# A change to a kernel

A Trainium2 kernel in raw Bass for eight cores. Each change is traced through the code before it is run; then its result is given, and at the end why.

## The inputs

From the reference program:

~~~python
D_MODEL = 1024
BATCH = 8
SEQ = 8192
DEPTH = 2
DEC_BATCH = 8
DEC_SEQ = 4096
PAST_LEN = 128
ATT_GROUPS = ((128, 1), (512, 4), (2048, 16))
ATT_HEADS = 8
ATT_HEAD_DIM = 64
ATT_GROUP_WIDTH = ATT_HEADS * ATT_HEAD_DIM
ATT_QKV_WIDTH = len(ATT_GROUPS) * 3 * ATT_GROUP_WIDTH
ROPE_DIM = ATT_HEAD_DIM // 4
ROPE_THETA = 500000.0
MLSTM_HEADS = 4
MLSTM_QK_DIM = D_MODEL // (2 * MLSTM_HEADS)
MLSTM_V_DIM = D_MODEL // MLSTM_HEADS
MLSTM_CHUNK = 128
MLSTM_IN_WIDTH = 2 * MLSTM_HEADS * MLSTM_QK_DIM + 2 * MLSTM_HEADS * MLSTM_V_DIM + 4 * MLSTM_HEADS
FFN_HIDDEN = int(math.ceil(8 * D_MODEL / 3 / 256)) * 256
N_MIXERS = 2
RMS_EPS = 1e-6
kernel_name = "hybrid_dilated_attn_mlstm_encoder"
def setup_inputs(seed: int = 0) -> dict:
    key = jax.random.key(seed)
    ks = iter(jax.random.split(key, 40))
    nrm = lambda shape, s=1.0: s * jax.random.normal(next(ks), shape, jnp.float32)
    dense = lambda fi, fo, s=1.0: nrm((fi, fo), s * fi ** -0.5)
    gain = lambda n: 1.0 + nrm((n,), 0.02)
    H = MLSTM_HEADS
    b_gates = jnp.concatenate([nrm((H,), 0.1), 3.0 + nrm((H,), 0.5), nrm((H,), 0.1), 3.0 + nrm((H,), 0.5)])
    return {
        "x_prompt": nrm((BATCH, SEQ, D_MODEL)),
        "x_sample": nrm((DEC_BATCH, DEC_SEQ, D_MODEL)),
        "c_prompt": nrm((BATCH, D_MODEL)),
        "c_sample": nrm((DEC_BATCH, D_MODEL)),
        "l0_ada_w": dense(D_MODEL, 6 * D_MODEL, 0.5),
        "l0_ada_b": nrm((6 * D_MODEL,), 0.02),
        "l0_norm1": gain(D_MODEL),
        "l0_attn_w_qkv": dense(D_MODEL, ATT_QKV_WIDTH),
        "l0_attn_w_o": dense(ATT_GROUP_WIDTH, D_MODEL),
        "l0_norm2": gain(D_MODEL),
        "l0_ffn_w_gu": dense(D_MODEL, 2 * FFN_HIDDEN),
        "l0_ffn_w_down": dense(FFN_HIDDEN, D_MODEL),
        "l1_ada_w": dense(D_MODEL, 6 * D_MODEL, 0.5),
        "l1_ada_b": nrm((6 * D_MODEL,), 0.02),
        "l1_norm1": gain(D_MODEL),
        "l1_mlstm_w_in": dense(D_MODEL, MLSTM_IN_WIDTH),
        "l1_mlstm_b_gates": b_gates,
        "l1_mlstm_head_norm": gain(MLSTM_HEADS * MLSTM_V_DIM),
        "l1_mlstm_w_out": dense(MLSTM_HEADS * MLSTM_V_DIM, D_MODEL),
        "l1_norm2": gain(D_MODEL),
        "l1_ffn_w_gu": dense(D_MODEL, 2 * FFN_HIDDEN),
        "l1_ffn_w_down": dense(FFN_HIDDEN, D_MODEL),
        "final_norm": gain(D_MODEL),
    }
~~~

## The kernel

This version passes the check below. Parts that the changes do not touch are left out, as marked.

~~~python
import numpy as np
from contextlib import ExitStack
import concourse.bass as bass
import concourse.mybir as mybir
from concourse.bass_utils import run_bass_kernel_spmd
F32 = mybir.dt.float32
BF16 = mybir.dt.bfloat16
AF = mybir.ActivationFunctionType
ALU = mybir.AluOpType
D = 1024
NK = 8
TT = 512
# ... lines 13 to 17 left out
class Dep:
    __slots__ = ("w", "r", "tw", "we", "tr", "pend", "const")
    def __init__(self):
        self.const = False
        self.w = None
        self.r = {}
        self.tw = 0.0
        self.we = None
        self.tr = {}
        self.pend = []
class V:
    __slots__ = ("ap", "dep")
    def __init__(self, ap, dep):
        self.ap = ap
        self.dep = dep
class Tile(Dep):
    __slots__ = ("h",)
    def __init__(self, h):
        super().__init__()
        self.h = h
# ... lines 38 to 57 left out
class Rec:
    __slots__ = ("eng", "go", "reads", "writes", "dur", "done", "deps")
    def __init__(self, eng, go, reads, writes, dur):
        self.eng = eng
        self.go = go
        self.reads = reads
        self.writes = writes
        self.dur = dur
        self.done = False
        self.deps = list(dict.fromkeys(reads + writes))
LAT = 0.15
class Prog:
    CE = ("pe", "act", "dve", "pool")
    ALLE = ("pe", "act", "dve", "pool", "sp")
    def __init__(self, nc):
        self.nc = nc
        self.es = ExitStack()
        self.esem = {e: self.es.enter_context(nc.semaphore("c_" + e)) for e in self.CE}
        self.cnt = {e: 0 for e in self.CE}
        self.ring = {}
        self.rpos = {}
        self.ruse = {}
        for q, n in (("sp", 28), ("pool", 20), ("act", 2)):
            self.ring[q] = [self.es.enter_context(nc.semaphore(f"d_{q}{i}")) for i in range(n)]
            self.rpos[q] = 0
            for s_ in self.ring[q]:
                self.ruse[s_] = 0
        self.seen = {e: {} for e in self.ALLE}
        self.stream = {e: [] for e in self.ALLE}
        self.nops = 0
        self.vt = {e: 0.0 for e in self.ALLE}
        self.vdma = 0.0
        self.lazy = []
# ... lines 91 to 153 left out
    def run(self, threads):
# ... lines 155 to 215 left out
    def _waits(self, eng, reads, writes, is_dma):
        need = {}
        def add(tok):
# ... lines 219 to 233 left out
        for k, v_ in need.items():
# ... lines 235 to 237 left out
            waits.append((k, v_))
# ... lines 239 to 254 left out
    def _op(self, eng, fn, reads, writes, dur):
# ... lines 256 to 262 left out
        self.stream[eng].append((waits, fn, self.esem[eng], 1))
        self.nops += 1
    def dma(self, q, out, in_, more=(), turn=False, after=(), gates=()):
        reads = [d for d in (in_.dep, *more) if not d.const]
        writes = [out.dep, *gates]
        dur = 0.55 if q == "pool" else 0.1
        after = list(after)
        self.later(q, lambda: self._dma(q, out, in_, reads, writes, dur, turn, after), reads, writes + after, dur)
    def _dma(self, q, out, in_, reads, writes, dur, turn, after):
        t = self._start(q, reads, writes + after) + dur
        self.vt[q] = t
        nb = _n(out) * _ap(out).shape[0] * (2 if _half(out) else 4)
# ... lines 275 to 281 left out
        if use > 0 and self.seen[q].get(sem, 0) < 16 * use:
            self.seen[q][sem] = 16 * use
            waits.append((sem, 16 * use))
# ... lines 285 to 288 left out
        if turn:
            self.stream[q].append((waits, lambda e: e.dma_start_transpose(out=oap, in_=iap), sem, 16))
        else:
            self.stream[q].append((waits, lambda e: e.dma_start(out=oap, in_=iap), sem, 16))
        self.nops += 1
    def barrier(self):
# ... lines 295 to 300 left out
        for e in self.ALLE:
            waits = []
            for k, v_ in toks:
                if self.seen[e].get(k, 0) < v_:
                    self.seen[e][k] = v_
                    waits.append((k, v_))
            if waits:
                self.stream[e].append((waits, None, None, 0))
# ... lines 309 to 337 left out
    def tt(self, eng, out, in0, in1, op, also=()):
        o, a, b = out.ap, in0.ap, in1.ap
        self.op(eng, lambda e: e.tensor_tensor(out=o, in0=a, in1=b, op=op), [in0, in1] + list(also), [out],
                self.cost(eng, out, in0, in1))
# ... lines 342 to 374 left out
        def fn(e, items=items):
# ... lines 376 to 380 left out
        for o, l, r, st, sp_ in items:
# ... lines 382 to 386 left out
        def fn(e, items=items):
# ... lines 388 to 392 left out
class Phase:
    def __init__(self, P, name):
        self.P = P
        self.nc = P.nc
        self.name = name
        self.es = ExitStack()
        self.n = 0
    def __enter__(self):
        return self
    def sb(self, shape, dt):
        self.n += 1
        h = self.es.enter_context(self.nc.sbuf_tensor(f"{self.name}_s{self.n}", list(shape), dt))
        return Tile(h)
    def ps(self, shape, dt=F32):
# ... lines 407 to 415 left out
class Parts:
    def __init__(self, h, n):
        self.h = h
        self.deps = [Dep() for _ in range(n)]
class Carve:
    def __init__(self, t, o=0):
        self.h = t.h
        self.o = o
    def sb(self, shape, dt):
        n = (2 if dt == F32 else 1)
        for k in shape[1:]:
            n *= k
        ap = self.h[0:shape[0], self.o:self.o + n]
        self.o += (n + 31) // 32 * 32
        assert self.o <= self.h.shape[1]
        if dt == F32:
            ap = ap.bitcast(F32)
        if len(shape) == 3:
            ap = ap.rearrange("p (a b) -> p a b", a=shape[1])
        return Tile(ap)
class Ring:
    def __init__(self, items):
        self.items = items
        self.i = 0
    def peek(self):
        return self.items[self.i % len(self.items)]
    def next(self):
        x = self.items[self.i % len(self.items)]
        self.i = (self.i + 1) % len(self.items)
        return x
# ... lines 446 to 472 left out
def build(S0, S1):
    nc = bass.Bass("TRN2", target_bir_lowering=False)
    T = S0 + S1
    NT = T // TT
    NJ = T // 128
    SEG = ((0, S0), (S0, S1))
    def seg_of_row(r0):
        return 0 if r0 < S0 else 1
    def din(name, shape, dt=F32):
        return nc.dram_tensor(name, list(shape), dt, kind="ExternalInput").ap()
    def dscr(name, shape, dt):
        return nc.dram_tensor(name, list(shape), dt, kind="Internal").ap()
# ... lines 485 to 500 left out
    wout_d = din("wout", [D, D])
    yp = nc.dram_tensor("yp", [S0, D], F32, kind="ExternalOutput").ap()
    ys = nc.dram_tensor("ys", [S1, D], F32, kind="ExternalOutput").ap()
    MOD = [dscr(f"MOD{l}", [2, 6 * D], F32) for l in range(2)]
    XA = dscr("XA", [T, D], F32)
    XB = dscr("XB", [T, D], F32)
    QKV = [dscr(f"QKV{g}", [T, 1544], BF16) for g in range(3)]
    OG = [dscr(f"OG{g}", [T, 520], F32) for g in range(3)]
# ... lines 509 to 514 stand in the diff
    HF = dscr("HF", [T, D], F32)
    dIN = Dep()
    dIN.const = True
    dMOD = [[Dep() for _ in range(12)] for _ in range(2)]
    dQ = [[Dep() for _ in range(NJ)] for _ in range(3)]
    P = Prog(nc)
# ... lines 521 to 529 left out
    def load_w(ph, wd, ncols, nk=NK, c0=0, k0=0):
        tiles = []
        for k in range(k0, k0 + nk):
            t = ph.sb([128, ncols], BF16)
            P.dma("pool", t[:], V(wd[k * 128:(k + 1) * 128, c0:c0 + ncols], dIN))
            tiles.append(t)
        return tiles
    def bcast(ap, n):
        return ap.unsqueeze(2).to_broadcast([128, ap.shape[1], n])
    def load_row(t, l, s, which):
        for hf in range(2):
            P.dma("sp", t[:, hf * 512:(hf + 1) * 512],
                  V(MOD[l][s:s + 1, which * D + hf * 512: which * D + (hf + 1) * 512].to_broadcast([128, 512]),
                    dMOD[l][which * 2 + hf]))
    def load_vrow(t, idx):
        P.dma("sp", t[:], V(vrow_d[0:1, idx * D:(idx + 1) * D].to_broadcast([128, D]), dIN))
    class Ada:
        def __init__(self, ph, aw_tiles, prow_tiles):
            self.aw = Ring(aw_tiles)
            self.prow = Ring(prow_tiles)
            self.br = Ring([ph.sb([2, 256], F32) for _ in range(2)])
            self.gr = Ring([ph.sb([2, 256], F32) for _ in range(2)])
            self.mr = Ring([ph.sb([2, 256], F32)])
        def load(self, l, cb):
            aap, adep = self.aw.next()
            br, gr = self.br.next(), self.gr.next()
            which = cb // 4
            P.dma("sp", V(aap, adep), V(adaw_d[l][:, cb * 256:(cb + 1) * 256].rearrange("(k p) f -> p k f", p=128), dIN))
            o = 5 * D + 6 * D * l + cb * 256
            P.dma("sp", br[:], V(vrow_d[:, o:o + 256], dIN))
            if which in (1, 4):
                o = (2 * l + (which == 4)) * D + (cb % 4) * 256
                P.dma("sp", gr[:], V(vrow_d[:, o:o + 256], dIN))
            return aap, adep, br, gr
        def gen(self, l, cbs):
            nxt = self.load(l, cbs[0])
            for i, cb in enumerate(cbs):
                aap, adep, br, gr = nxt
                if i + 1 < len(cbs):
                    nxt = self.load(l, cbs[i + 1])
                pr = self.prow.next()
                mr = self.mr.next()
                pap = pr.h[0:2, 0:256]
                for k0 in range(0, 8, 2):
                    yield [adep, sc], [pr]
                    P.mm([(pap, sc.h[:, k, :], aap[:, k, :], k == 0, k == 7) for k in range(k0, k0 + 2)], [adep, sc], [pr])
                P.tt("dve", mr[:], V(pap, pr), br[:], ALU.add)
                if cb // 4 in (1, 4):
                    P.stt(mr[:], mr[:], 1.0, gr[:], ALU.add, ALU.mult)
                P.dma("pool", V(MOD[l][:, cb * 256:(cb + 1) * 256], dMOD[l][cb // 2]), mr[:])
    class Norm:
        def __init__(self, ph, rstd, nx=3, nh=2, ntmp=2):
            self.x_r = Ring([ph.sb([128, D], F32) for _ in range(nx)])
            self.tmp_r = Ring([ph.sb([128, D], F32) for _ in range(ntmp)])
            self.h_r = Ring([ph.sb([128, D], BF16) for _ in range(nh)])
            self.ss_r = Ring([ph.sb([128, 2], F32) for _ in range(4)])
            self.a = ph.sb([128, D], F32)
            self.sh = ph.sb([128, D], F32)
            self.rstd = rstd
# ... lines 589 to 608 left out
    class ResAdd:
        def __init__(self, ring):
            self.t_r = ring
# ... lines 612 to 640 left out
    class A2:
        def __init__(self, ph, s_, o, pc, nb, npe=3):
            self.pc, self.nb = pc, nb
            self.v_r = Ring([Parts(ph.sb([128, pc + 1, 520], BF16).h, 3) for _ in range(nb)])
            self.qT_r = Ring([ph.sb([128, 4, pc * 128], BF16) for _ in range(nb)])
            self.kT_r = Ring([Parts(ph.sb([128, 4, (pc + 1) * 128], BF16).h, 3) for _ in range(nb)])
            self.pe_r = Ring([ph.sb([128, 4, 256], BF16) for _ in range(npe)])
            self.pt_r = Ring([ph.sb([128, 8, 256], BF16) for _ in range(4)])
            self.os_r = Ring([ph.sb([128, 2, 260], F32) for _ in range(2)])
            self.s_, self.o = Ring(s_), Ring(o)
            self.ctx = {}
# ... lines 652 to 654 left out
        def deps(self, g, r0, n, d):
            return dQ[g][r0 // 128:(r0 + d * (n - 1)) // 128 + 1]
        def issue_loads(self, pc):
# ... lines 658 to 661 left out
            NQT = L // 128
            qT, kT, v = self.qT_r.next(), self.kT_r.next(), self.v_r.next()
# ... lines 664 to 667 left out
            def kv(r, n, i, u, half):
# ... lines 669 to 690 left out
        def threads(self, pieces, made=None, more=None):
            self.nprep = self.nsc = self.npv = 0
            self.free = set()
            self.pts = {}
            self.n = len(pieces)
            return [self.pv(pieces), self.score(pieces), self.prep(pieces, made, more)]
        def prep(self, pieces, made, more):
            for i, pc in enumerate(pieces):
                yield lambda: self.npv >= i - self.nb + 1
                if made is not None:
                    s, g, p, n0, nq = pc
                    soff, S = SEG[s]
                    d = GROUPS[g][1]
                    last = soff + p + d * min(128 * (n0 + nq) + 63, S // d - 1)
                    yield lambda: made(last) or not more()
                    if not more():
                        self.n = i
                        return
                self.issue_loads(pc)
                self.nprep = i + 1
        def score(self, pieces):
            G_ = 0
            for i, pc in enumerate(pieces):
# ... lines 714 to 717 left out
                v, qT, kT, nq, NQT = self.ctx[pc]
                for u in range(nq + 1):
# ... lines 720 to 729 left out
                    for q in range(2):
                        yield kT.deps + [qT], [self.s_]
                        sx = self.s_.next()
                        items = []
                        for ci in range(2):
                            c = 2 * q + ci
                            for hh in range(2):
                                pr = slice(hh * 64, (hh + 1) * 64)
# ... lines 738 to 747 left out
        def pv(self, pieces):
            for i, pc in enumerate(pieces):
# ... lines 750 to 755 left out
                v, qT, kT, nq, NQT = self.ctx[pc]
                for n in range(nq):
                    yield lambda: (i, n + 1) in self.pts
                    osb = self.os_r.next()
                    two = [self.pts[i, n], self.pts[i, n + 1]]
                    for hv in range(2):
                        yield [two[0][0], two[1][0]] + v.deps, [self.o]
                        o = self.o.next()
                        items = []
# ... lines 765 to 785 left out
    wo_t, wout_t = [], []
    def mem_gu(l, q, mem):
        wgq[l][q] = [mem.sb([128, 2, (JQ[q + 1] - JQ[q]) * 128], BF16) for _ in range(NK)]
    def load_gu(l, q, old=()):
# ... lines 790 to 794 left out
    with Phase(P, "a") as ph:
# ... lines 796 to 800 left out
        nm = Norm(ph, "exp", nx=2, ntmp=1)
# ... lines 802 to 805 left out
        sps = ph.ps([128, 2, 512], F32)
        qk_r = Ring([[ph.ps([128, 512], F32) for _ in range(2)]])
        v_r = Ring([ph.ps([128, 512], F32)])
        ops_ = ph.ps([128, 512], F32)
        a2 = A2(ph, [sps, ph.ps([128, 2, 512], F32)], [ops_], 4, 2)
        cv = Carve(pre)
        awt = []
        for _ in range(2):
            t = cv.sb([128, 8, 256], F32)
# ... lines 815 to 823 stand in the diff
        for st in st_r.items:
            P.memset("pool", V(st.h[:, 1024:1544].rearrange("p (h c) -> p h c", c=65)[:, :, 64:65], st.deps[2]), 1.0)
        xs = {}
        ctx = {}
        def ld(t):
            x = nm.x_r.next()
            cs = cs_r.next()
            P.dma("sp", x[:], V(xin[t * 128:(t + 1) * 128, :], dIN))
            P.dma("sp", cs[:], V(rope_d[t * 128:(t + 1) * 128, :], dIN))
            xs[t] = (x, cs)
        cnt = {"prep": 0, "main": 0, "ada": 0}
        def prep():
            for t in range(NJ):
                yield lambda: cnt["main"] >= t - 1
                if t not in xs:
                    ld(t)
                if t + 1 < NJ:
                    ld(t + 1)
                x, cs = xs.pop(t)
                if t * 128 in (0, S0):
                    nm.rows(0, 0, seg_of_row(t * 128))
                hT = hT_r.next()
                ctx[t] = (hT, cs)
                nm.go(x, hT.h[:], hT)
                cnt["prep"] = t + 1
        def main():
            for t in range(NJ):
# ... lines 851 to 854 left out
                for g in range(3):
                    qk = qk_r.next()
                    vv = v_r.next()
                    st = st_r.next()
# ... lines 859 to 873 left out
                    for c, e, op in ((0, 8, ALU.subtract), (8, 0, ALU.add)):
                        P.tt("dve", V(o4[:, :, :, c:c + 8], st.deps[0]), V(a4[:, :, :, c:c + 8], ra_),
                             V(b4[:, :, :, e:e + 8], rb_), op, also=[st.deps[1]])
# ... lines 877 to 880 left out
                    P.copy("act", V(st.h[:, 1024:1544].rearrange("p (h c) -> p h c", c=65)[:, :, 0:64], st.deps[2]),
                           V(vv.h[:].rearrange("p (h c) -> p h c", c=64), vv))
                    P.dma("pool", V(QKV[g][t * 128:(t + 1) * 128, :], dQ[g][t]), V(st.h[:], st.deps[0]), st.deps[1:])
                cnt["main"] = t + 1
# ... lines 885 to 890 stand in the diff
            yield lambda: cnt["ada"] >= 1
            yield from prep()
        pieces = all_pieces()
        def attend():
            yield lambda: cnt["ada"] == 2 and cnt["main"] >= 4
            cnt["att"] = 1
            old = [t for _, t in awt]
            cv = Carve(pre)
            for k in range(4):
                t = cv.sb([128, D], BF16)
                P.dma("pool", t[:], V(wo_d[k * 128:(k + 1) * 128, :], dIN), after=old)
                wo_t.append(t)
            mem_gu(0, 0, cv)
            load_gu(0, 0, old)
        cnt["att"] = 0
        P.run([prep_after(), ada_all(), attend(),
               *a2.threads(pieces, lambda r: cnt["att"] and cnt["main"] > r // 128, lambda: cnt["main"] < NJ), main()])
# ... lines 908 to 910 left out
    def f1_phase(l, reg):
        fa = l == 0
        nkc = 4 if fa else 8
        XI = xin if fa else XB
        wdt = None
        with Phase(P, f"f1_{l}") as ph:
            wot = wo_t if fa else wout_t
# ... lines 918 to 929 stand in the diff
                mem_gu(l, q, mems[q])
            gt1 = (ph if fa else cpre).sb([128, D], F32)
# ... lines 932 to 939 stand in the diff
            if fa:
                og_r = Ring([[ph.sb([128, 520], F32) for _ in range(3)] for _ in range(1)])
                rd_r = Ring([ph.sb([128, 8], F32) for _ in range(2)])
                a2 = A2(Carve(reg), [ph.ps([128, 2, 512], F32)], [ph.ps([128, 512], F32)], 2, 2, 2)
                sides = a2.threads(split(pieces, 2), lambda r: cnt["h"] >= 4, lambda: True)
                tord = list(range(NT))
            else:
                hng = cpre.sb([128, D], F32)
                P.dma("sp", hng[:], V(hn_d, dIN))
                P.ts("dve", hng[:], hng[:], 0.5, ALU.mult)
                og_r = Ring([[ph.sb([128, D], F32) for _ in range(2)] for _ in range(1)])
                s4_r = Ring([ph.sb([128, 8], F32) for _ in range(2)])
                chain = Chain(ph, Ring([ph.ps([128, 4, 128], F32)]), Ring([ph.ps([128, 1, 512], F32)]),
# ... lines 953 to 971 stand in the diff
                    if b not in gate:
                        gate[b] = Dep()
                        more, gates = dOG[b], [gate[b]]
                    else:
                        more = [gate[b]]
                for t_, src in zip(og, OG if fa else (HF, SO)):
# ... lines 978 to 984 stand in the diff
                rd = rd_r.next()
                a3 = og[0].h[:].rearrange("p (h c) -> p h c", c=65)
                P.recip(V(rd.h[:].unsqueeze(2), rd), V(a3[:, :, 64:65], og[0]))
                P.tt("dve", V(ytm.h[:].rearrange("p (h c) -> p h c", c=64), ytm), V(a3[:, :, 0:64], og[0]),
# ... lines 989 to 998 stand in the diff
                P.stt(so[:], so[:], 1.0, hng[:], ALU.add, ALU.mult)
                P.ts("dve", s4[:, 0:4], s4[:, 0:4], 1.0 / 256, ALU.mult, EPS, ALU.add)
                P.tt("pool", s4[:, 4:8], s4[:, 0:4], V(nhalf.h[:].to_broadcast([128, 4]), nhalf), ALU.pow)
                for h in range(4):
                    hs_ = slice(h * 256, (h + 1) * 256)
# ... lines 1004 to 1030 stand in the diff
                        for c0 in range(0, nkc, 4):
                            if c0:
                                yield [yT] + wot, [pso]
                            P.mm([(pso.h[:], yT.h[:, c, :], wot[c].h[:, hf * 512:(hf + 1) * 512],
                                   c == 0, c == nkc - 1) for c in range(c0, c0 + 4)], [yT] + wot, [pso])
                        t = nm.tmp_r.next()
                        cols = slice(hf * 512, (hf + 1) * 512)
                        P.tt("dve", t[:, cols], pso[:], gt1[:, cols], ALU.mult)
                        P.tt("dve", x[:, cols], x[:, cols], t[:, cols], ALU.add)
                    P.dma("pool", V(XA[j * 128:(j + 1) * 128, :], Dep()), x[:])
                    hx[n] = x
                    cnt["r"] = n + 1
            def norm():
                for n in range(NJ):
                    j = jord[n]
                    tt, jj = j // 4, j % 4
                    yield lambda: cnt["r"] > n and cnt["main"] >= n // 4 - 1
                    s = seg_of_row(j * 128)
                    if n == 0 or s != seg_of_row(jord[n - 1] * 128):
                        nm.rows(l, 1, s)
                    if n % 4 == 0:
                        ctx[tt] = hT_r.next()
                    hT = ctx[tt]
                    nm.go(hx.pop(n), hT.h[:, :, jj * 128:(jj + 1) * 128], hT.deps[jj])
                    cnt["h"] = n + 1
            def unit(tt, jf):
# ... lines 1057 to 1064 left out
                for o in (0, 1):
# ... lines 1066 to 1073 left out
                    if o == 0:
                        if easy:
                            P.act(sa[:], dst[:], AF.Silu)
                        else:
                            P.act(sa[:], dst[:], AF.Tanh, scale=0.5)
                            P.stt(sa[:], sa[:], 1.0, dst[:], ALU.add, ALU.mult)
# ... lines 1080 to 1084 left out
                P.dma("pool", V(MT[jf * 128:(jf + 1) * 128, tt * TT:(tt + 1) * TT], Dep()), mt[:])
            def main():
                for i in range(0, NT):
                    if i == 0:
                        for q in range(4):
                            for e in range(2):
                                yield lambda: cnt["h"] >= 4 * e + 4
                                for jf in range(JQ[q], JQ[q + 1]):
                                    yield from unit(tord[e], jf)
                                if q == 3:
                                    cnt["main"] = e + 1
                    elif i > 1:
                        yield lambda: cnt["h"] >= 4 * i + 4
                        for jf in range(NJF):
                            yield from unit(tord[i], jf)
                        cnt["main"] = i + 1
            def down():
                yield lambda: a2.npv >= a2.n
                cv = Carve(reg)
                old = a2.all_deps()
                for k in range(NJF):
                    t = cv.sb([128, D], BF16)
                    P.dma("pool", t[:], V(wdn_d[l][k * 128:(k + 1) * 128, :], dIN), after=old)
                    wdt.append(t)
# ... lines 1109 to 1115 stand in the diff
            cnt["r"] = 0
            wdt = []
            if fa:
# ... lines 1119 to 1125 stand in the diff
            many = 1
            if len(wdt) < NJF:
                k0 = len(wdt)
                many = 3
                wdt = wdt + load_w(Carve(reg, k0 * D), wdn_d[l], D, nk=NJF - k0, k0=k0)
            mT_r = Ring([Parts(ph.sb([128, NJF, TT], BF16).h, 4) for _ in range(2)])
            nx = 3 if last else 4
            x_r = Ring([ph.sb([128, D], F32) for _ in range(nx)])
# ... lines 1134 to 1137 left out
            threads = [] if extra is None else [extra(ph, cnt)]
            if not last:
                nm = Norm(ph, "pow", nx=0, nh=2, ntmp=0)
# ... lines 1141 to 1157 left out
            def post(j, x):
# ... lines 1159 to 1164 left out
                r0 = j * 128
# ... lines 1166 to 1201 left out
            def main():
# ... lines 1203 to 1228 left out
    def ada1(ph, cnt):
        aw = [ph.sb([128, 8, 256], F32) for _ in range(2)]
        ada = Ada(ph, [(t.h[:], t) for t in aw], [ph.ps([128, 512], F32)])
# ... lines 1232 to 1236 left out
    class Held:
        def __init__(self, q, k, v, kT, gd, deps):
            self.q, self.k, self.v, self.kT, self.gd = q, k, v, kT, gd
            self.qd, self.kd, self.vd, self.kTd, self.gdd = deps
        def g(self, c0, c1):
            return V(self.gd[:, c0:c1], self.gdd)
    class Chain:
        def __init__(self, ph, s_, u_, c_, hp):
            self.hp = hp
            self.chat = [ph.sb([128, 257], F32) for _ in range(4)]
            self.cbf = [ph.sb([128, 257], BF16) for _ in range(4)]
            self.at_r = Ring([ph.sb([128, 4, 128], BF16) for _ in range(2)])
            self.u_r = Ring([ph.sb([128, 4, 257], F32) for _ in range(2)])
# ... lines 1250 to 1264 stand in the diff
            for dr, s in jobs:
# ... lines 1266 to 1288 stand in the diff
                yield [x.kTd, x.qd], [self.s_]
                sp_ = self.s_.next()
                P.mm([(sp_.h[:, h, :], x.kT[:, h, :], x.q[:, h, :], True, True) for h in range(4)], [x.kTd, x.qd], [sp_])
                at = self.at_r.next()
                msk = m01.h[:, c[0] * 128:(c[0] + 1) * 128].unsqueeze(1).to_broadcast([128, 4, 128])
                P.tt("dve", at[:], sp_[:], V(msk, m01), ALU.mult)
# ... lines 1295 to 1305 stand in the diff
                        P.memset("pool", self.cbf[h][:], 0.0)
                at = self.ats.pop(n)
                x = self.held.pop(n)
                us = self.u_r.next()
                rr = self.rr_r.next()
                for p_ in range(4 // hp):
                    rd = [at, x.vd, x.qd] + self.cbf[hp * p_:hp * p_ + hp]
                    yield [x.kd, x.vd], [self.c_]
                    pc = self.c_.next()
                    P.mm([(pc.h[:, b, 0:257], x.k[:, (hp * p_ + b) * 128:(hp * p_ + b + 1) * 128],
# ... lines 1316 to 1326 left out
                    items = []
                    for b in range(hp):
                        h = hp * p_ + b
                        va = x.v[:, h * 257:(h + 1) * 257]
                        items.append((pu.h[:, b, 0:257], at.h[:, h, :], va, True, False))
                        items.append((pu.h[:, b, 0:257], x.q[:, h, :], self.cbf[h].h[:], False, True))
                    P.mm(items, rd, [pu])
                    P.copy("act", us[:, hp * p_:hp * p_ + hp, :], pu[:, :, 0:257])
                    for b in range(hp):
                        h = hp * p_ + b
                        P.act(self.cbf[h][:], self.chat[h][:], AF.Copy, scale=x.g(8 + dr * 4 + h, 9 + dr * 4 + h))
                P.act(V(rr.h[:, 0:4].unsqueeze(2), rr), us[:, :, 256:257], AF.Abs)
# ... lines 1339 to 1350 stand in the diff
        cpre = Carve(pre)
        wi = [cpre.sb([128, 3088], BF16) for _ in range(5)] + [ph.sb([128, 3088], BF16) for _ in range(3)]
        def load_wi():
            for k in range(NK):
                P.dma("pool", wi[k][:], V(win_d[k * 128:(k + 1) * 128, :], dIN))
        f2_phase(0, False, ada1, wdt0, load_wi)
        uneg = ph.sb([128, 384], F32)
        P.dma("pool", uneg[:], V(uneg_d, dIN))
# ... lines 1359 to 1369 left out
        gd_r = Ring([ph.sb([128, 4, 16], F32) for _ in range(3)])
        mmr = Ring([ph.ps([128, 512], F32) for _ in range(3)])
        s_r = Ring([ph.ps([128, 4, 128], F32)])
        u_r = Ring([ph.ps([128, 2, 512], F32)])
        c_r = Ring([ph.ps([128, 2, 512], F32)])
        for kv in kv_r.items:
            P.memset("pool", V(kv.h[:, 1024:2052].rearrange("p (h c) -> p h c", c=257)[:, :, 256:257], kv.deps[2]), 1.0)
# ... lines 1377 to 1383 stand in the diff
                hT = hT_r.next()
                for jj in range(0, 4, 2):
                    P.dma("sp", hT[:, jj:jj + 2], V(HT[4 * tt + jj:4 * tt + jj + 2].rearrange("j p (k t) -> p j k t", k=NK), dIN))
                ctx[tt] = hT
        def main():
            for tt in range(NT):
                yield lambda: tt in ctx and ch.nu >= 4 * tt - 6
                hT = ctx.pop(tt)
                gt, ll, aa, ea, gd = gt_r.next(), ll_r.next(), a_r.next(), ea_r.next(), gd_r.next()
# ... lines 1393 to 1408 left out
                    P.mm([(t.h[:], lhs(k), rhs(k), False, k == NK - 1) for k in range(4, 8)], [hT] + wi, [t])
                    return t
                qs = q_r.next()
# ... lines 1412 to 1418 stand in the diff
                P.mm([(pbv[:, 0], uneg.h[:, 0:128], ll.h[:, :, 0:4], True, True),
                      (pbv[:, 1], uneg.h[:, 128:256], ll.h[:, :, 4:8], True, True),
                      (pbv[:, 2], uneg.h[:, 256:384], ll.h[:, :, 0:4], True, True),
# ... lines 1422 to 1426 left out
                for dd in range(2):
                    P.tt("dve", aa[:, :, dd * 4:dd * 4 + 4], V(gi[:, dd, :, 0, :], gt), V(pbv[:, dd], pbs), ALU.subtract)
# ... lines 1429 to 1435 stand in the diff
                    yield lambda: ch.nu >= n - NB + 1
                    kv = kv_r.next()
                    kT = kT_r.next()
                    pk = yield from mm8(lambda k: hT.h[:, j, k, :], lambda k: wi[k].h[:, 512:1024])
                    for dd in range(2):
                        P.stt(V(kv.h[:, dd * 512:(dd + 1) * 512].rearrange("p (h c) -> p h c", h=4), kv.deps[dd]),
                              V(pk.h[:].rearrange("p (h c) -> p h c", h=4), pk), KS,
                              V(bcast(ea.h[:, j, dd * 4:dd * 4 + 4], 128), ea), ALU.mult, ALU.mult)
                        if dd == 0:
                            P.dma("sp", kT[:], V(kv.h[:, 0:512], kv.deps[0]), turn=True)
                    for b in range(2):
# ... lines 1447 to 1453 stand in the diff
                    for b in range(2):
                        po = yield from mm8(lambda k: hT.h[:, j, k, :], lambda k: wi[k].h[:, 2048 + b * 512:2560 + b * 512])
                        P.copy("act", so[:, b * 512:(b + 1) * 512], po[:])
                    P.dma("pool", V(SO[r0:r0 + 128, :], Dep()), so[:])
# ... lines 1458 to 1466 stand in the diff
    P.flush()
    return nc, P
_CACHE = {}
def make_in_maps(inp, S0, S1, cores):
    c = host_consts()
    rope = np.concatenate([rope_table(S0), rope_table(S1)], axis=0)
# ... lines 1473 to 1489 left out
    for i in cores:
        xp = np.asarray(inp["x_prompt"][i], np.float32)[:S0]
        xs = np.asarray(inp["x_sample"][i], np.float32)[:S1]
# ... lines 1493 to 1500 left out
def kernel(**inputs):
    S0, S1 = 8192, 4096
# ... lines 1503 to 1511 left out
~~~

## The check

Each version is built for the chip and then run in the instruction-level simulator with its race detector on. The run must end, and the outputs must be finite and agree with the reference within bounds. A version can fail by a data race, a semaphore race, a deadlock, NaN or inf, wrong values, a read of memory that it has not written, or a refusal by the build. The simulator fills memory that was never written with NaN and refuses most reads of bytes that still belong to an earlier tile. The race detector takes semaphore waits and drains, with what follows from them, as order. Queue order serves between TensorE's matmuls and transposes, except in the row-tile case below; on another engine it does not order a compute instruction's write after an earlier compute instruction's read, whatever the distance. It also counts as data races, when nothing orders them, two engines on one PSUM bank and 32-partition quadrant, reads included; two matmuls from different row tiles of one tiling mode into one bank and quadrant; and two Pool instructions in which different Q7 cores both read or both write the same 16 partitions, the cores being counted from each operand's start partition. A wait on an engine's compute instruction covers its earlier compute instructions. Most reads of SBUF or PSUM bytes last written under another tensor's name are refused, padding included.

## Change 1, to the kernel above

~~~diff
--- before.py
+++ after.py
@@ -509,6 +509,8 @@
     MT = dscr("MT", [FFN, T], BF16)
     QT1 = dscr("QT1", [512, T], BF16)
     KV1 = dscr("KV1", [T, 1540], BF16)
+    ST = dscr("ST", [128, 1028], F32)
+    SB = dscr("SB", [128, 1028], BF16)
     HT = dscr("HT", [NJ, 128, D], BF16)
     SO = dscr("SO", [T, D], F32)
     GD = dscr("GD", [T, 16], F32)
@@ -815,9 +817,10 @@
             awt.append((t.h, t))
         ada = Ada(ph, awt, [ops_])
         g0 = ada.gen(0, list(range(8)))
-        for g in range(3):
+        def load_qkv(g):
             for k in range(NK):
                 P.dma("pool", wq[g][k][:], V(wqkv_d[k * 128:(k + 1) * 128, g * 1536:(g + 1) * 1536], dIN))
+        load_qkv(0)
         P.dma("pool", amask[:], V(amask_d, dIN))
         P.dma("pool", m01[:], V(m01_d, dIN))
         P.dma("pool", bgt[:], V(bg_d, dIN))
@@ -885,6 +888,8 @@
         def ada_all():
             yield from g0
             cnt["ada"] = 1
+            load_qkv(1)
+            load_qkv(2)
             yield from ada.gen(0, list(range(8, 24)))
             cnt["ada"] = 2
         def prep_after():
@@ -918,12 +923,7 @@
             if fa:
                 mems = [None, ph, ph, ph]
             else:
-                cv = Carve(reg)
                 cpre = Carve(pre)
-                for k in range(nkc):
-                    t = cv.sb([128, D], BF16)
-                    P.dma("pool", t[:], V(wout_d[k * 128:(k + 1) * 128, :], dIN))
-                    wot.append(t)
                 mems = [None, cpre, ph, ph]
             nm = Norm(ph, "pow", nx=2, nh=2, ntmp=1)
             for q in range(1, 4):
@@ -932,8 +932,9 @@
             hT_r = Ring([Parts(ph.sb([128, NK, TT], BF16).h, 4) for _ in range(2)])
             sa_r = Ring([ph.sb([128, TT], F32) for _ in range(2 if fa else 1)])
             mt_r = Ring([ph.sb([128, TT], BF16) for _ in range(3)])
-            yT_r = Ring([ph.sb([128, nkc, 128], BF16) for _ in range(2 if fa else 1)])
-            ytm_r = Ring([ph.sb([128, nkc * 128], BF16) for _ in range(1)])
+            two = (ph, ph if fa else Carve(reg, 8 * D))
+            yT_r = Ring([m.sb([128, nkc, 128], BF16) for m in two])
+            ytm_r = Ring([m.sb([128, nkc * 128], BF16) for m in two])
             ab_r = Ring([ph.ps([128, TT], F32) for _ in range(4)])
             pso_r = Ring([ph.ps([128, 512], F32)])
             cnt = {"y": 0, "h": 0, "main": 0}
@@ -953,19 +954,19 @@
                               Ring([ph.ps([128, 1, 512], F32)]), 1)
                 chain.rings(ph, 3)
                 chain.room = lambda n: cnt["y"] >= n - 1
-                sides = chain.threads([(1, 0), (1, 1)], True)
+                chain.save(False)
+                sides = chain.threads([(1, 0), (1, 1)], True, HEAD)
                 tord = list(range(S0 // TT - 1, -1, -1)) + list(range(NT - 1, S0 // TT - 1, -1))
             jord = [tt * 4 + jj for tt in tord for jj in (range(4) if fa else range(3, -1, -1))]
             xs = {}
+            yts = {}
             hx = {}
             ctx = {}
             gate = {}
             def ld(n):
                 j = jord[n]
-                x = nm.x_r.next()
                 og = og_r.next()
                 r = slice(j * 128, (j + 1) * 128)
-                P.dma("sp", x[:], V(XI[r, :], dIN))
                 more, gates = (), ()
                 if fa:
                     b = blk_of(j * 128)
@@ -978,7 +979,7 @@
                     P.dma("sp", t_[:], V(src[r, :], dIN), more, gates=gates)
                     if gates:
                         more, gates = [gate[b]], ()
-                xs[n] = (x, og)
+                xs[n] = og
             def mix_a(og, ytm, n):
                 P.tt("dve", og[0][:], og[0][:], og[1][:], ALU.add)
                 P.tt("dve", og[0][:], og[0][:], og[2][:], ALU.add)
@@ -989,10 +990,10 @@
                      V(bcast(rd.h[:], 64), rd), ALU.mult)
             def mix_b(og, ytm, n):
                 hf, so = og
-                hb = chain.outs.pop(n)
                 s4 = s4_r.next()
                 h4 = hf.h[:].rearrange("p (h c) -> p h c", h=4)
-                P.tt("dve", V(h4, hf), V(h4, hf), hb[:, :, 0:256], ALU.add)
+                if n >= HEAD:
+                    P.tt("dve", V(h4, hf), V(h4, hf), chain.outs.pop(n)[:, :, 0:256], ALU.add)
                 P.act(so[:], so[:], AF.Tanh, scale=0.5)
                 for h in range(4):
                     P.act(ytm[:, h * 256:(h + 1) * 256], hf[:, h * 256:(h + 1) * 256], AF.Square, accum_out=s4[:, h:h + 1])
@@ -1004,27 +1005,34 @@
                     P.stt(ytm[:, hs_], hf[:, hs_], s4[:, 4 + h:5 + h], so[:, hs_], ALU.mult, ALU.mult)
             def weights():
                 for q in range(1, 4):
-                    yield lambda: cnt["h"] >= 2 + 2 * q
+                    yield lambda: cnt["h"] >= 3 * q
                     load_gu(l, q)
             def loader():
                 for n in range(NJ):
-                    yield lambda: cnt["h"] >= n - 1 and cnt["y"] >= n
+                    yield lambda: cnt["y"] >= n - len(og_r.items) + 1
                     if fa:
                         yield lambda: ablk[blk_of(jord[n] * 128)] == 0
                     ld(n)
-            def front():
+            def mixer():
                 for n in range(NJ):
-                    j = jord[n]
-                    yield lambda: n in xs and (fa or n in chain.outs)
-                    s = seg_of_row(j * 128)
-                    if n == 0 or s != seg_of_row(jord[n - 1] * 128):
-                        load_row(gt1, l, s, 2)
-                    x, og = xs.pop(n)
+                    yield lambda: n in xs and (fa or n < HEAD or n in chain.outs) and cnt["r"] >= n - 1
+                    og = xs.pop(n)
                     ytm = ytm_r.next()
                     yT = yT_r.next()
                     (mix_a if fa else mix_b)(og, ytm, n)
                     P.dma("sp", yT[:], ytm[:], turn=True)
+                    yts[n] = yT
                     cnt["y"] = n + 1
+            def front():
+                for n in range(NJ):
+                    j = jord[n]
+                    yield lambda: n in yts and cnt["h"] >= n - 1
+                    s = seg_of_row(j * 128)
+                    if n == 0 or s != seg_of_row(jord[n - 1] * 128):
+                        load_row(gt1, l, s, 2)
+                    yT = yts.pop(n)
+                    x = nm.x_r.next()
+                    P.dma("sp", x[:], V(XI[j * 128:(j + 1) * 128, :], dIN))
                     for hf in range(2):
                         yield [yT] + wot, [pso_r]
                         pso = pso_r.next()
@@ -1109,7 +1117,7 @@
             def down_head():
                 yield lambda: cnt["r"] == NJ
                 cv = Carve(reg)
-                for k in range(10):
+                for k in range(8):
                     t = cv.sb([128, D], BF16)
                     P.dma("pool", t[:], V(wdn_d[l][k * 128:(k + 1) * 128, :], dIN), after=wot)
                     wdt.append(t)
@@ -1119,7 +1127,7 @@
                 sides.append(down())
             else:
                 sides.append(down_head())
-            P.run([weights(), loader(), norm(), front()] + sides + [main()])
+            P.run([weights(), loader(), norm(), front(), mixer()] + sides + [main()])
         return wdt
     def f2_phase(l, last, extra=None, wdt=None, wnext=None):
         with Phase(P, f"f2_{l}") as ph:
@@ -1250,15 +1258,25 @@
             self.rr_r = Ring([ph.sb([128, 8], F32) for _ in range(2)])
             self.s_, self.u_, self.c_ = s_, u_, c_
             self.outs = {}
+            self.sum = None
             self.room = lambda n: True
+            self.begin = lambda: True
         def rings(self, ph, nb):
             self.qT_r = Ring([ph.sb([128, 4, 128], BF16) for _ in range(nb)])
             self.k_r = Ring([ph.sb([128, 512], BF16) for _ in range(nb)])
             self.v_r = Ring([ph.sb([128, 1028], BF16) for _ in range(nb)])
             self.gd_r = Ring([ph.sb([128, 16], F32) for _ in range(nb + 1)])
             self.kT_r = Ring([ph.sb([128, 4, 128], BF16) for _ in range(nb)])
-        def threads(self, jobs, loads=None):
-            self.ns = self.nu = 0
+        def save(self, out):
+            for h in range(4):
+                for buf, st in ((self.chat[h], ST), (self.cbf[h], SB)):
+                    d = V(st[:, h * 257:(h + 1) * 257], Dep())
+                    if out:
+                        P.dma("pool", d, buf[:])
+                    else:
+                        P.dma("sp", buf[:], d)
+        def threads(self, jobs, loads=None, skip=0, stop=None):
+            self.ns = self.nu = skip
             self.held = {}
             self.ats = {}
             ch = []
@@ -1266,23 +1284,34 @@
                 soff, S = SEG[s]
                 order = list(range(S // 128)) if dr == 0 else list(range(S // 128 - 1, -1, -1))
                 ch += [(dr, i == 0, soff + j * 128) for i, j in enumerate(order)]
+            self.skip, self.prev = skip, None
+            ch = ch[:stop]
             return [self.cell(ch), self.score(ch)] + ([self.loader(ch)] if loads else [])
         def load(self, n, c):
             dr, first, r0 = c
             qT, k, v, gd, kT = self.qT_r.next(), self.k_r.next(), self.v_r.next(), self.gd_r.next(), self.kT_r.next()
-            P.dma("sp", qT[:], V(QT1[:, r0:r0 + 128].rearrange("(h p) t -> p h t", p=128), dIN))
-            P.dma("sp", kT[:], V(KV1[r0:r0 + 128, 0:512], dIN), turn=True)
-            P.dma("sp", k[:], V(KV1[r0:r0 + 128, 0:512], dIN))
-            P.dma("sp", v[:], V(KV1[r0:r0 + 128, 512:1540], dIN))
-            P.dma("sp", gd[:], V(GD[r0:r0 + 128, :], dIN))
+            P.dma("sp", qT[:], V(QT1[:, r0:r0 + 128].rearrange("(h p) t -> p h t", p=128), dQT[r0 // TT]))
+            P.dma("sp", kT[:], V(KV1[r0:r0 + 128, 0:512], dKV[r0 // 128]), turn=True)
+            P.dma("sp", k[:], V(KV1[r0:r0 + 128, 0:512], dKV[r0 // 128]))
+            P.dma("sp", v[:], V(KV1[r0:r0 + 128, 512:1540], dKV[r0 // 128]))
+            P.dma("sp", gd[:], V(GD[r0:r0 + 128, :], dGQ[r0 // TT]))
             self.held[n] = Held(qT.h[:], k.h[:], v.h[:], kT.h[:], gd.h[:], (qT, k, v, kT, gd))
         def loader(self, ch):
             nb = len(self.k_r.items)
+            if self.skip:
+                dr, first, r0 = ch[self.skip - 1]
+                gd = self.gd_r.next()
+                P.dma("sp", gd[:], V(GD[r0:r0 + 128, :], dGQ[r0 // TT]))
+                self.prev = Held(None, None, None, None, gd.h[:], (None, None, None, None, gd))
             for n, c in enumerate(ch):
-                yield lambda: self.nu >= n - nb + 1
+                if n < self.skip:
+                    continue
+                yield lambda: self.begin() and self.nu >= n - nb + 1
                 self.load(n, c)
         def score(self, ch):
             for n, c in enumerate(ch):
+                if n < self.skip:
+                    continue
                 yield lambda: self.nu >= n - 1
                 yield lambda: n in self.held
                 x = self.held[n]
@@ -1295,11 +1324,15 @@
                 self.ats[n] = at
                 self.ns = n + 1
         def cell(self, ch):
+            hp = self.hp
             prev = None
-            hp = self.hp
             for n, c in enumerate(ch):
+                if n < self.skip:
+                    continue
                 dr, first, r0 = c
                 yield lambda: self.ns > n and self.room(n)
+                if n == self.skip and n:
+                    prev = self.prev
                 if first:
                     prev = None
                     for h in range(4):
@@ -1339,12 +1372,22 @@
                 P.tt("dve", rr[:, 0:4], rr[:, 0:4], x.g(dr * 4, dr * 4 + 4), ALU.max)
                 P.recip(rr[:, 4:8], rr[:, 0:4])
                 P.tt("pool", us[:, :, 0:256], us[:, :, 0:256], V(bcast(rr.h[:, 4:8], 256), rr), ALU.mult)
+                hv = HF[r0:r0 + 128, :].rearrange("p (h c) -> p h c", h=4)
                 if dr == 0:
-                    P.dma("pool", V(HF[r0:r0 + 128, :].rearrange("p (h c) -> p h c", h=4), Dep()), us[:, :, 0:256])
+                    P.dma("pool", V(hv, dHF[r0 // 128]), us[:, :, 0:256])
+                elif self.sum is not None:
+                    P.dma("sp", self.sum[:], V(hv, dHF[r0 // 128]))
+                    P.tt("dve", self.sum[:], self.sum[:], us[:, :, 0:256], ALU.add)
+                    P.dma("pool", V(hv, dHF[r0 // 128]), self.sum[:])
                 else:
                     self.outs[n] = us
                 prev = x
                 self.nu = n + 1
+    HEAD = 8
+    dKV = [Dep() for _ in range(NJ)]
+    dGQ = [Dep() for _ in range(NT)]
+    dQT = [Dep() for _ in range(NT)]
+    dHF = [Dep() for _ in range(NJ)]
     reg = G.sb([128, NJF * D], BF16)
     with Phase(P, "b") as ph:
         wdt0 = f1_phase(0, reg)
@@ -1377,7 +1420,11 @@
         ctx = {}
         KS = float(128 ** -0.5)
         cnt = {"main": 0}
-        ch = Chain(Carve(reg), s_r, u_r, c_r, 2)
+        ch = Chain(ph, s_r, u_r, c_r, 2)
+        cb = Chain(ph, s_r, u_r, c_r, 2)
+        cb.rings(ph, 2)
+        cb.sum = ph.sb([128, 4, 256], F32)
+        cb.begin = lambda: cnt["main"] >= S0 // TT + 1 and ch.nu >= S0 // 128
         def prep():
             for tt in range(NT):
                 yield lambda: cnt["main"] >= tt - 1
@@ -1412,7 +1459,7 @@
                 for c in range(4):
                     pf = yield from mm8(lambda k: wi[k].h[:, c * 128:(c + 1) * 128], lambda k: hT.h[:, :, k, :])
                     P.copy("act", qs[:, c, :], pf[:])
-                P.dma("pool", V(QT1[:, tt * TT:(tt + 1) * TT].rearrange("(h p) t -> p h t", p=128), Dep()), qs[:])
+                P.dma("pool", V(QT1[:, tt * TT:(tt + 1) * TT].rearrange("(h p) t -> p h t", p=128), dQT[tt]), qs[:])
                 yield [ll, uneg], [mmr]
                 pb = mmr.next()
                 pbv = pb.h[:, 0:64].rearrange("p (z j h) -> p z j h", z=4, j=4)
@@ -1429,7 +1476,7 @@
                     P.act(gd[:, :, dd * 4:dd * 4 + 4], V(pbv[:, dd], pbs), AF.Exp, scale=-1.0)
                     P.act(gd[:, :, 8 + dd * 4:12 + dd * 4], V(pbv[:, 2 + dd], pbs), AF.Exp)
                 P.act(ea[:], aa[:], AF.Exp)
-                P.dma("pool", V(GD[tt * TT:(tt + 1) * TT, :].rearrange("(j p) c -> p j c", p=128), Dep()), gd[:])
+                P.dma("pool", V(GD[tt * TT:(tt + 1) * TT, :].rearrange("(j p) c -> p j c", p=128), dGQ[tt]), gd[:])
                 for j in range(4):
                     r0 = tt * TT + j * 128
                     n = tt * 4 + j
@@ -1447,7 +1494,7 @@
                         pv = yield from mm8(lambda k: hT.h[:, j, k, :], lambda k: wi[k].h[:, 1024 + b * 512:1536 + b * 512])
                         P.copy("dve", V(kv.h[:, 1024 + b * 514:1024 + (b + 1) * 514].rearrange("p (h c) -> p h c", c=257)[:, :, 0:256], kv.deps[2]),
                                V(pv.h[:].rearrange("p (h c) -> p h c", c=256), pv))
-                    P.dma("pool", V(KV1[r0:r0 + 128, :], Dep()), V(kv.h[:, 512:2052], kv.deps[1]), [kv.deps[2]])
+                    P.dma("pool", V(KV1[r0:r0 + 128, :], dKV[r0 // 128]), V(kv.h[:, 512:2052], kv.deps[1]), [kv.deps[2]])
                     ch.held[n] = Held(qs.h[:, :, j * 128:(j + 1) * 128], kv.h[:, 0:512], kv.h[:, 1024:2052], kT.h[:], gd.h[:, j, :],
                                       (qs, kv.deps[0], kv.deps[2], kT, gd))
                     so = so_r.next()
@@ -1458,9 +1505,17 @@
                 cnt["main"] = tt + 1
         def guw():
             yield lambda: cnt["main"] >= NT - 8
+            cv = Carve(reg)
+            for k in range(8):
+                t = cv.sb([128, D], BF16)
+                P.dma("pool", t[:], V(wout_d[k * 128:(k + 1) * 128, :], dIN))
+                wout_t.append(t)
             mem_gu(1, 0, Carve(reg, 10240))
             load_gu(1, 0)
-        P.run([*ch.threads([(0, 0), (0, 1)]), prep(), main(), guw()])
+        def tail():
+            yield lambda: cb.nu >= HEAD
+            cb.save(True)
+        P.run([*ch.threads([(0, 0), (0, 1)]), *cb.threads([(1, 0)], True, 0, HEAD), prep(), main(), guw(), tail()])
     wdt1 = f1_phase(1, reg)
     f2_phase(1, True, None, wdt1)
     P.barrier()
~~~

### Trace

1. The diff, hunk by hunk.
 - `ST`, `SB`: DRAM scratch, F32 and BF16, [128,1028].
 - `load_qkv(g)`: the weights of groups 1 and 2 load after the first `g0` pass.
 - `f1_phase`: the wout load leaves; `yT_r` and `ytm_r` get two slots, the second at `Carve(reg, 8 * D)` for layer 1.
 - `chain.save(False)` and `threads(..., HEAD)`; `ld` no longer loads x.
 - `mix_b` adds `chain.outs` only for `n >= HEAD`.
 - `weights()` moves from `cnt["h"] >= 2 + 2 * q` to `3 * q`; `loader` condition changes; `front` splits into `mixer` and `front`.
 - `down_head` loads 8 tiles, not 10.
 - `Chain` gains `save`, `skip`, `stop`, `prev`, `sum`, `begin`; DRAM deps `dKV`, `dGQ`, `dQT`, `dHF`.
 - mLSTM phase: `ch` moves from `reg` to `ph`; a second chain `cb`; wout loads in `guw`; `tail` saves the state.

2. `load_qkv(1)` and `(2)` are issued when `g0` ends, before `cnt["ada"]` can reach 2. Does `main` touch `wq[1]` earlier? `prep_after` waits `cnt["ada"] >= 1`, and `ada_all` runs from that assignment through both loads with no yield between. The loads are recorded before `prep` starts, so any projection comes later. Closed.

3. `reg` layout. NJF = 2816/128 = 22, so `reg` has 22528 BF16 elements. wout takes 0..8191, the second `yT` 8192..9215, the second `ytm` 9216..10239, and `Carve(reg, 10240)` holds gate/up quarter 0. No overlap. `down_head` rewrites 0..8191 with `after=wot`, and the rest starts at `k0 * D` = 8192 in the next phase. `ch` left `reg`, so wout landing there in `guw` no longer meets the chain's tiles.

4. Mixer and front rings. `mixer` n waits `cnt["r"] >= n - 1`: n=2 needs r=1, so front 0 has recorded its reads of slot 0. `front` n waits `cnt["h"] >= n - 1`: n=2 needs h=1, so x slot 0 has been normalised. `loader` with one og slot waits y >= n. Rings hold, and mixer 0, front 0, norm 0 start with no cycle.

5. Chain hand-over. `cb` runs `(1, 0)` and stops at 8: j = 63..56 for S0 = 8192. Layer 1's `jord` begins with j = 63..56, so HF rows already hold the sum for n < 8. `save(True)` writes all four 257-column slices, so `ST` and `SB` are filled before `save(False)` reads them. `loader` fetches `ch[7]`'s gates as `prev`; with nb = 3 there are four gate slots, and load 11 waits nu >= 9, when `prev` is no longer the old one. The arithmetic closes. The drain of `cell`'s `pc` lies in omitted lines, so whether sharing the one-slot `c_r` between two chains is safe at that point is not shown.

6. HF update in `cb`: the sp load reads `dHF[r0 // 128]`, DVE adds, the pool DMA writes under the same dep. `begin` needs `ch.nu >= S0 // 128`, so the forward writes of segment 0 are recorded first. DMA dtypes match on sp, no cast. Closed.

7. `weights()`: `yield lambda: cnt["h"] >= 3 * q` then `load_gu(l, q)`. Thresholds are 3, 6, 9 where they were 4, 6, 8. Can h reach 9 before quarter 3 is needed?
 `norm` n waits `cnt["main"] >= n // 4 - 1`. For n = 0..3 this is main >= -1, for n = 4..7 main >= 0, for n = 8 main >= 1. With main = 0, norm finishes n = 0..7 and sets h = 8, then stops.

8. Who raises main to 1? In `main()`, i = 0: `for q in range(4)`, `for e in range(2)`, `yield lambda: cnt["h"] >= 4 * e + 4`, the units of the quarter, and only `if q == 3: cnt["main"] = e + 1`. So main becomes 1 after all units of q = 3, e = 0.
 Trips: q = 0 needs h 4 and then 8; q = 1 uses the load made at h >= 3; q = 2 the load at h >= 6; q = 3, e = 0 needs h >= 4, already met at h = 8.
 Quarter 3's load needs h = 9, h = 9 needs norm 8, norm 8 needs main = 1, and main = 1 needs the units of quarter 3. The old threshold 8 was exactly the highest h available. The circle is closed in both layers.

9. Does it stop or run through? The printed yield before q = 3 is only the h condition; it is true. The tiles `wgq[l][3]` exist, because `mem_gu(l, q, mems[q])` allocates them at phase start, separately from `load_gu`. A tile with no recorded writer has `w = None`, so a dependency list gives nothing to wait for. On the printed lines `main` therefore issues quarter 3's matmuls for `tord[0]` with no load recorded before them. The first lines of `unit` are omitted; a guard there that waited for the load would stop on the same circle, but none is printed.

10. What do those matmuls read? `mems[3]` is `ph`, a fresh SBUF tensor of phase `f1_0`. Nothing writes it before unit q = 3. The bytes are either never written or last written under an earlier tensor's name, and the simulator refuses the latter. The load recorded later, once h = 9, orders itself after those reads and cannot help. The second half, e = 1, may meet the same bytes.

11. Weighing. The circle of steps 7 and 8 is met on every schedule in layer 0, before layer 1's new chain hand-over is exercised. The SBUF use of the mLSTM phase (now with two chains of about 16.5 KB in `ph`, `cb`'s rings and sum) cannot be totalled from the printed lines and remains a smaller possibility of refusal. The forecast is a read of gate/up weights of quarter 3 that have not been loaded, with a stop on the circle as the alternative if an unseen guard exists.

Verdict before the run: it reads memory that it has not written, or goes out of bounds (chance of passing: 5 in 100).

### Result

The version read memory that it had not written, or went out of bounds.

~~~text
RuntimeError: Attempt to read data for sbuf tensor f1_0_s28 (id: 109) accessed memory that's potentially conflicting with
  - a_s47 (line 404, 
~~~

## Trying a fix

Steps 7 to 10 found it. In `f1_0` the printed allocations give 11 tiles to `Norm`, then eight per quarter, so `f1_0_s28` is `wgq[0][3][0]`, still last written as `a_s47`; the message is cut there. Quarter 3's threshold must not exceed 8.

~~~diff
--- before.py
+++ after.py
@@ -1006,5 +1006,5 @@
             def weights():
                 for q in range(1, 4):
-                    yield lambda: cnt["h"] >= 3 * q
+                    yield lambda: cnt["h"] >= min(3 * q, 8)
                     load_gu(l, q)
             def loader():
~~~

The thresholds become 3, 6 and 8. `norm` reaches 8 with `cnt["main"]` at 0, so quarter 3 can load before its units, as in the kernel that passed. No space is added, and the build had already ended. The first fault may have hidden another in the mLSTM phase: `ch` and `cb` share the one-slot `c_r`, whose drain stands in left-out lines. A yield before that drain would give wrong values. The rest of the hand-over closes, so passing is more likely. Chance of passing: 77 in 100.

The patched version passed the check.

The passing run confirms that quarter 3's load, started at h = 8, is recorded before its units; the patched version was not run on a chip. It cures the fault: thresholds 3 and 6 stay, and only the wait for h = 9 is given up. `main` still tests `cnt["h"]` and no count of recorded loads; a guard there alone, with the wait for h = 9 kept, would have stopped on the same circle instead of reaching the refused read. The forecast's yield before the `c_r` drain was a guess at left-out lines.

## Why change 1 failed

The deciding rule is in the check's text: most reads of SBUF bytes last written under another tensor's name are refused, and the read of `f1_0_s28` was. Before the change `2 + 2 * q` gave 8 for quarter 3, a value that h reaches while `cnt["main"]` is still 0, so the load was recorded ahead of the units. A chip would also multiply by stale bytes, since the failing version orders no load before those matmuls; not run.

The trace in hindsight. Steps 7 and 8 hold and decided it.

Step 9 rested on the omitted first lines of `unit`. The result settles that no guard there waits for the load, so there was a refused read and not a stop on the circle. Step 10 left open whether the bytes were unwritten or another tensor's; the message settles it for the latter.

Of the two doubts named as unshown, the SBUF total (step 11) is answered: a version is built before it is run, and the failing version ran as far as this read. On `c_r` shared by two chains (step 5), the patched version passed with the sharing in place, so the check met no fault there; the lines of the drain are still not printed.

To carry over. When a progress threshold that starts a load is raised, compute the highest value that counter can reach before the consumer of the load runs, and check that the threshold does not exceed it and that the load is recorded before the consumer's reads. A wait in the consumer for the load itself does not open such a circle; it only stops on it.
